# A change to a kernel

A Trainium2 kernel in raw Bass. Each change is traced through the code before it is run; then its result is given, and at the end why.

## The inputs

From the reference program:

~~~python
D_MODEL = 1024
BATCH = 1
SEQ = 512
DEPTH = 2
N_MIXERS = 2
CHUNK = 128
GMLP_WIDTH = D_MODEL
GMLP_GROUPS = 8
GMLP_GROUP_DIM = GMLP_WIDTH // GMLP_GROUPS
RWKV_HEAD = 64
RWKV_HEADS = D_MODEL // RWKV_HEAD
DECAY_LORA = 64
AAA_LORA = 64
MV_LORA = 32
GATE_LORA = 160
D_FF = 4 * D_MODEL
N_A = (DEPTH + 1) // 2
N_B = DEPTH // 2
N_VRES = max(N_B - 1, 0)
ALPHA = (2.0 * DEPTH) ** 0.25
BETA = (8.0 * DEPTH) ** -0.25
LN_EPS = 1e-5
GN_EPS = 64e-5
kernel_name = 'hybrid_gmlp_rwkv7_deepnorm_trunk'
~~~

The reference program's inputs, by name, type and shape:

~~~text
x: float32 [1, 512, 1024]
ln1_g: float32 [2, 1024]
ln1_b: float32 [2, 1024]
ln2_g: float32 [2, 1024]
ln2_b: float32 [2, 1024]
ffn_w1: float32 [2, 1024, 4096]
ffn_w2: float32 [2, 4096, 1024]
gm_w_in: float32 [1, 1024, 2048]
gm_vn_g: float32 [1, 1024]
gm_vn_b: float32 [1, 1024]
gm_ws: float32 [1, 8, 128, 128]
gm_bs: float32 [1, 8, 128]
gm_w_out: float32 [1, 1024, 1024]
rw_mu: float32 [1, 6, 1024]
rw_w_rkv: float32 [1, 3, 1024, 1024]
rw_w0: float32 [1, 1024]
rw_w1: float32 [1, 1024, 64]
rw_w2: float32 [1, 64, 1024]
rw_a0: float32 [1, 1024]
rw_a1: float32 [1, 1024, 64]
rw_a2: float32 [1, 64, 1024]
rw_g1: float32 [1, 1024, 160]
rw_g2: float32 [1, 160, 1024]
rw_k_k: float32 [1, 1024]
rw_k_a: float32 [1, 1024]
rw_r_k: float32 [1, 16, 64]
rw_gn_g: float32 [1, 1024]
rw_gn_b: float32 [1, 1024]
rw_w_o: float32 [1, 1024, 1024]
rw_v0: float32 [0, 1024]
rw_v1: float32 [0, 1024, 32]
rw_v2: float32 [0, 32, 1024]
~~~

## The kernel

This version passes the check below. Parts that the changes do not touch are left out, as marked.

~~~python
import math
from contextlib import ExitStack
import concourse.bass as bass
from concourse import mybir
P = 128
SLOTS = 4
LN_EPS = 1e-5
GN_EPS = 64e-5
BASE = 8
LEVELS = (8, 16)
Q = 32
ALU = mybir.AluOpType
# ... lines 13 to 25 left out
        self.i, self.t, self.half = i, i // 2, i % 2
    def nth(self, per_step, k):
        return self.i * per_step + k
# ... lines 29 to 32 left out
def trunk(nc, x, ln1_g, ln1_b, ln2_g, ln2_b, ffn_w1, ffn_w2, gm_w_in, gm_vn_g, gm_vn_b, gm_ws, gm_bs,
          gm_w_out, rw_mu, rw_w_rkv, rw_w0, rw_w1, rw_w2, rw_a0, rw_a1, rw_a2, rw_g1, rw_g2, rw_k_k,
          rw_k_a, rw_r_k, rw_gn_g, rw_gn_b, rw_w_o, out):
    _, S, D = x.shape
    depth, _, FF = ffn_w1.shape
    GROUPS = gm_ws.shape[1]
    TT, KT, FT = S // P, D // P, FF // P
    ALPHA = (2.0 * depth) ** 0.25
    HALF = D // 2
    HEADS, N = rw_r_k.shape[1:]
    LORA, GLORA = rw_w1.shape[2], rw_g1.shape[2]
    HH = HEADS // 2
# ... lines 45 to 50 stand in the diff
        return lambda k: v[k, :, c0:c0 + D]
    def columns(w):
        v = w.rearrange("(k p) (f c) -> f p k c", p=P, c=P)
        return lambda f: v[f]
    stream = [("v", "rows", KT, rows(gm_w_in[0], D)), ("u", "columns", KT, columns(gm_w_in[0][:, 0:D])),
              ("gm_out", "rows", KT, rows(gm_w_out[0])),
              ("up0", "columns", FT, columns(ffn_w1[0])), ("down0", "rows", FT, rows(ffn_w2[0])),
# ... lines 58 to 70 left out
    with ExitStack() as ctx:
# ... lines 72 to 87 left out
        a_hi = sb("a_hi", [P, SLOTS, S], F32R)
        a_lo = sb("a_lo", [P, SLOTS, S], F32R)
        PAD = 8
        xT = sb("xT", [P, KT, PAD + S])
        x_tok = sb("x_tok", [P, TT, D])
        xT_hi = sb("xT_hi", [P, KT, S], F32R)
        xT_lo = sb("xT_lo", [P, KT, S], F32R)
        big = sb("big", [P, FT, S])
        gains = sb("gains", [P, 2, D])
        ident = sb("ident", [P, P])
        relu = sb("relu", [P, 2, S])
# ... lines 99 to 103 left out
        uT = sb("uT", [P, KT, S], at=place["big"] + 16384)
        gatedT = sb("gatedT", [P, KT, S], at=place["big"] + 32768)
# ... lines 106 to 109 left out
        def over(name, shape):
            size = 4
            for n in shape[1:]:
                size *= n
            where, cursor[0] = cursor[0], cursor[0] + (size + 31) // 32 * 32
            assert cursor[0] <= cursor[1], name
            return sb(name, shape, at=where)
        cursor[:] = place["big"] + (FT * S - 4 * D) * 4, place["gains"]
        k_k, k_a, r_k = (over(name, [P, D]) for name in ("k_k", "k_a", "r_k"))
        start = over("start", [P, 2, PAIRS, P])
        cursor[:] = place["relu"], place["relu"] + 4 * D
        keep_before = over("keep_before", [P, 2, P])
        keep_block = over("keep_block", [P, P])
# ... lines 123 to 137 left out
        low_w = over("low_w", [LORA + 1, S])
        low_a = over("low_a", [LORA + 1, S])
        low_g = over("low_g", [P, S])
        low_gb = over("low_gb", [P, S])
        xxT = over("xxT", [P, KT, S])
        lora_mix = over("lora_mix", [P, 2, 3, S])
        mix = over("mix", [P, SLOTS, S])
        stage = over("stage", [P, 2, D])
        cursor[:] = place["xT_hi"], place["k_k"]
        early = over("early", [P, 2, 4, HALF])
        late = over("late", [P, 3, 2, HALF])
        SIG, AA, KK, RR = range(4)
# ... lines 150 to 153 left out
        turned4 = over("turned4", [P, 2, PAIRS, 4, P])
        p_prev0, p_inv0, p_mid0 = (sb(name, [P, HALF], at=place["turned4"] + (PAIRS * 4 * P + m * HALF) * 4)
                                   for m, name in enumerate(("p_prev0", "p_inv0", "p_mid0")))
        kkn, scratch, k_gain = (over(name, [P, HALF]) for name in ("kkn", "scratch", "k_gain"))
        block_n = over("block_n", [P, HH, BASE])
        xs, y_square, rk, bonus_v = (over(name, [P, HALF]) for name in ("xs", "y_square", "rk", "bonus_v"))
        yc = over("yc", [P, 2, HALF])
        cursor[:] = place["raw"] + D * 4, place["x_tok"]
        gram = over("gram", [P, 2, HH, 4, P])
        B_A, B_R, K_A, K_R = range(4)
        inverse = over("inverse", [P, 2, HH, 2 * Q])
        diag, in_block, grown, grown_t, left = (over(name, [P, HH, Q]) for name in
                                                ("diag", "in_block", "grown", "grown_t", "left"))
# ... lines 167 to 173 stand in the diff
        cursor[0] = cursor[1] - TT * D * 4
        y_tok = over("y_tok", [P, TT, D])
        yT = sb("yT", [P, KT, S], at=place["early"])
        gn = sb("gn", [P, 2, D], at=place["gains"])
        mu = sb("mu", [P, 6, KT])
        mu_rows = sb("mu_rows", [6 * KT, P])
        halves = sb("halves", [P, 2])
        select = sb("select", [P, BASE])
        decays = sb("decays", [P, 3, PAIRS, 2])
        passing = sb("passing", [P, PAIRS])
# ... lines 184 to 186 left out
        bank = [ctx.enter_context(nc.psum_tensor(f"bank{b}", [P, S], F32)) for b in range(8)]
# ... lines 188 to 210 left out
        cum_summed, lx_ready, exp_ready = sem("cum_summed"), sem("lx_ready"), sem("exp_ready")
# ... lines 212 to 214 left out
        gram_summed, gram_ready, base_ready = sem("gram_summed"), sem("gram_ready"), sem("base_ready")
        spread_ready, replicated, base_linked = sem("spread_ready"), sem("replicated"), sem("base_linked")
        diag_ready, level_ready, level_summed, left_ready, level_grown, corner_ready, placed = (
            sem("diag_ready"), sem("level_ready"), sem("level_summed"), sem("left_ready"), sem("level_grown"),
            sem("corner_ready"), sem("placed"))
# ... lines 220 to 223 left out
        mu_in, mu_turned, mu_ready = sem("mu_in"), sem("mu_turned"), sem("mu_ready")
        y_summed, s_summed = sem("y_summed"), sem("s_summed")
        yc_ready, yq_ready, yvar_ready, ystd_ready, yr_ready, bonus_ready = (
            sem("yc_ready"), sem("yq_ready"), sem("yvar_ready"), sem("ystd_ready"), sem("yr_ready"),
            sem("bonus_ready"))
        prep_linked, end_linked, pool_linked, rk_scaled = (
# ... lines 230 to 244 stand in the diff
            for i in range(STEPS):
                iteration(Step(i), Step(i - 1) if i else None, Step(i + 1) if i + 1 < STEPS else None,
                          Step(i - 2) if i > 1 else None)
        block = ctx.enter_context(nc.Block())
        @block.sync
        def _(sp):
# ... lines 251 to 258 left out
            def load_early(t, half):
                sp.dma_start(early[:, half, :, :],
# ... lines 261 to 267 left out
            for name, _, count, source in stream:
                if count == KT:
                    for i in range(count // SLOTS):
                        for j in range(SLOTS):
# ... lines 272 to 274 left out
                            if (name, i, j) == ("rw_out", 0, 1):
# ... lines 276 to 283 left out
                                for step in range(2, STEPS + 2):
                                    if step < STEPS:
# ... lines 286 to 291 left out
                                sp.wait_ge(y_summed, STEPS - 1)
# ... lines 293 to 339 left out
        def _(pool):
# ... lines 341 to 369 left out
            then(nc.gpsimd.memset(keep_block[:], 1.0))
            blocks = keep_block[:].rearrange("p (m c) -> p m c", c=BASE)
            keep(blocks, ALU.is_ge, [[-BASE, P // BASE], [0, BASE]], 0, 1)
            keep(blocks, ALU.is_ge, [[BASE, P // BASE], [0, BASE]], BASE - 1, -1)
            then(nc.gpsimd.memset(keep_near[:], 1.0))
            for m in range(P // Q):
                near = keep_near[quadrant(m), :].rearrange("p (m c) -> p m c", c=BASE)
                keep(near, ALU.is_ge, [[-BASE, Q // BASE], [0, BASE]], 0, 1)
                keep(near, ALU.is_ge, [[BASE, Q // BASE], [0, BASE]], BASE - 1, -1)
# ... lines 379 to 396 left out
            def level_of(q, level):
                pool.wait_ge(spread_ready, q.nth(1, 1))
                if q.i:
                    pool.wait_ge(level_summed, q.nth(6, 0) - 6 + 2 * level + 1)
                nc.gpsimd.tensor_tensor(level_m[level][:], diag[:],
                                        keep_level[level][:].unsqueeze(1).broadcast_to([P, HH, Q]), ALU.mult
# ... lines 403 to 411 left out
            def scale_k(n):
                now, gain = early[:, n.half], k_a[:, n.half * HALF:(n.half + 1) * HALF]
# ... lines 414 to 417 left out
                link(1, nc.gpsimd.tensor_tensor(k_gain[:], now[:, AA, :], gain, ALU.mult))
                if n.i == 0:
                    link(2, nc.gpsimd.tensor_tensor(k_gain[:], k_gain[:], gain, ALU.subtract))
                    pool.wait_ge(kk_scaled, n.nth(1, 1))
                    link(3, nc.gpsimd.tensor_tensor(k_gain[:], k_gain[:], now[:, KK, :], ALU.mult))
                    nc.gpsimd.tensor_tensor(now[:, KK, :], now[:, KK, :], k_gain[:], ALU.add).then_inc(k_ready, 1)
# ... lines 424 to 428 left out
                nc.gpsimd.tensor_tensor(now[:, KK, :], now[:, KK, :], k_gain[:], ALU.mult).then_inc(k_ready, 1)
            def bonus_terms(n):
                half, col = n.half, slice(n.half * HALF, (n.half + 1) * HALF)
# ... lines 432 to 435 left out
                nc.gpsimd.tensor_tensor(rk[:], early[:, half, RR, :], early[:, half, KK, :], ALU.mult
                                        ).then_inc(rk_scaled, 1)
                pool.wait_ge(rk_scaled, n.nth(1, 1))
                nc.gpsimd.tensor_tensor(rk[:], rk[:], r_k[:, col], ALU.mult).then_inc(rk_ready, 1)
                pool.wait_ge(rk_ready, n.nth(1, 1))
            def finish(s):
                half, col, now = s.half, slice(s.half * HALF, (s.half + 1) * HALF), yc[:, s.i % 2, :]
# ... lines 443 to 446 left out
                link(1, nc.gpsimd.tensor_tensor(now, now, gn[:, 0, col], ALU.mult))
                link(2, nc.gpsimd.tensor_tensor(now, now, gn[:, 1, col], ALU.add))
                pool.wait_ge(bonus_scaled, s.nth(1, 1))
                link(3, nc.gpsimd.tensor_tensor(now, now, bonus_v[:], ALU.add))
                pool.wait_ge(late_in[s.i % 3], s.loaded_late())
                nc.gpsimd.tensor_tensor(y_tok[:, s.t, col], now, late[:, s.i % 3, GG, :], ALU.mult
                                        ).then_inc(late_used, 1)
                pool.wait_ge(late_used, s.nth(1, 1))
            def iteration(q, s, n, before):
# ... lines 456 to 461 left out
                if n and before:
                    pool.wait_ge(gram_ready, n.nth(HH, 1))
# ... lines 464 to 468 left out
            then(nc.gpsimd.tensor_scalar(k_rest[:], k_a[:], -1.0, 1.0, ALU.mult, ALU.add))
# ... lines 470 to 475 left out
            finish(Step(STEPS - 2))
            pool.wait_ge(y_summed, STEPS)
            low_groups(first_slab["rw_out"] // SLOTS, SLABS // SLOTS)
        @block.scalar
        def _(act):
# ... lines 481 to 622 left out
            def square_kk(n):
                act.wait_ge(kk_scaled, n.nth(1, 1))
                nc.scalar.activation(scratch[:], kkn[:], ACT.Square).then_inc(kk_squared, 1)
            def norm_of(n):
                act.wait_ge(ss_ready, n.nth(1, 1))
                nc.scalar.activation(small[:, NORM, :], small[:, SQ, :], ACT.Sqrt).then_inc(norm_ready, 1)
            def decays_of(n):
# ... lines 630 to 636 stand in the diff
                nc.scalar.activation(mid[:], bank[cum][:], ACT.Exp).then_inc(exp_ready, 1)
            def turned_pairs(n):
                for p in range(PAIRS):
                    act.wait_ge(turned_summed, n.nth(PAIRS, p + 1))
                    nc.scalar.activation(turned4[:, n.half, p].rearrange("p a t -> p (a t)"), bank[gram_banks(n)[p]][:],
                                         ACT.Copy).then_inc(turned_ready, 1)
            products = ("key", "receptance", "value")
# ... lines 644 to 677 left out
            def copy_diagonal(q):
                act.wait_ge(gram_ready, q.nth(HH, PAIRS))
                if q.i:
                    act.wait_ge(level_ready, q.nth(2, 0))
                    act.wait_ge(spread_ready, q.nth(1, 0))
# ... lines 683 to 685 left out
            TOP, BOTTOM = slice(0, MID), slice(MID, P)
            def copy_xa(s):
# ... lines 688 to 691 left out
                nc.scalar.activation(xs[TOP, :], bank[X_BANK][TOP, :], ACT.Copy).then_inc(chain_copied, 1)
            def copy_ua(s):
                act.wait_ge(ua_summed, s.nth(1, 1))
                nc.scalar.activation(us[TOP, :], bank[U_BANK][TOP, :], ACT.Copy).then_inc(chain_copied, 1)
            def copy_xb(s):
                act.wait_ge(x_carried, s.nth(1, 1))
                nc.scalar.activation(xs[BOTTOM, :], bank[X_BANK][BOTTOM, :], ACT.Copy).then_inc(chain_copied, 1)
            def copy_ub(s):
                act.wait_ge(ub_summed, s.nth(1, 1))
                nc.scalar.activation(us[BOTTOM, :], bank[U_BANK][BOTTOM, :], ACT.Copy).then_inc(chain_copied, 1)
            def copy_left(q, level):
                act.wait_ge(level_summed, q.nth(6, 2 * level + 1))
                nc.scalar.activation(left[:].rearrange("p h c -> p (h c)"), bank[LEVEL][:, 0:HH * Q], ACT.Copy
                                     ).then_inc(left_ready, 1)
            def copy_corner(q):
# ... lines 707 to 710 left out
                for m in (0, 2):
                    nc.scalar.activation(inverse[quadrant(m), q.half, :, Q:2 * Q],
                                         bank[LEVEL][quadrant(m), HH * Q:].rearrange("p (h c) -> p h c", c=Q), ACT.Copy
                                         ).then_inc(corner_ready, 1)
            def square_y(s):
                act.wait_ge(yc_ready, s.nth(1, 1))
# ... lines 717 to 719 left out
            def scale_y(s):
                act.wait_ge(yr_ready, s.nth(1, 1))
                for h in range(HH):
                    now = of_head(yc[:, s.i % 2, :], h)
                    last = nc.scalar.activation(now, now, ACT.Copy, scale=small[:, YR, h:h + 1])
                last.then_inc(y_scaled, 1)
            def scale_bonus(s):
                act.wait_ge(late_in[s.i % 3], s.loaded_late())
                act.wait_ge(bonus_ready, s.nth(1, 1))
                if s.i:
                    act.wait_ge(late_used, s.i)
                for h in range(HH):
# ... lines 732 to 748 stand in the diff
            def iteration(q, s, n, before):
                copy_diagonal(q)
                if s:
                    copy_xa(s)
                if n:
                    square_kk(n)
                if before:
                    scale_bonus(before)
                if s:
                    copy_ua(s)
                if n:
                    decays_of(n)
# ... lines 761 to 782 stand in the diff
            scale_bonus(Step(STEPS - 2))
            scale_y(Step(STEPS - 2))
            def turned_y(t, h):
                act.wait_ge(y_turned[h], t + 1)
                nc.scalar.activation(yT[:, 4 * h:4 * h + 4, t * P:(t + 1) * P],
                                     bank[TURN_BANK[2 * t + h]][:].rearrange("p (k t) -> p k t", t=P), ACT.Copy
# ... lines 789 to 799 left out
            copy_ub(last_step)
            turned_y(3, 0)
            act.wait_ge(yT_ready[0], TT)
            act.wait_ge(y_summed, STEPS)
# ... lines 804 to 818 left out
            act.wait_ge(late_used, STEPS)
# ... lines 820 to 831 left out
        def _(dve):
# ... lines 833 to 852 left out
            def normalise(y, var_before, result, between=None):
# ... lines 854 to 863 left out
                then(nc.vector.scalar_tensor_tensor(y, y, mean_var[:, 0:1], gains[:, 0, :],
                                                    ALU.subtract, ALU.mult))
                nc.vector.scalar_tensor_tensor(y, y, rstd[:, 0:1], gains[:, 1, :],
                                               ALU.mult, ALU.add).then_inc(result, 1)
            def residual_norm(name, which, times, split=True):
                dve.wait_ge(gains_in, 32 * (which + 2))
                product = row_products.index(name)
                for t in range(TT):
# ... lines 872 to 875 left out
                    for h in range(2):
                        y = x_tok[:, t, h * HALF:(h + 1) * HALF]
                        last = done.inc(nc.vector.scalar_tensor_tensor(y, y, ALPHA, bank[2 * t + h][:],
                                                                       ALU.mult, ALU.add))
# ... lines 880 to 888 left out
            def low_x(t, times):
                for h in range(2):
                    k = slice(4 * h, 4 * h + 4)
# ... lines 892 to 896 left out
            def split_x(t, times):
                dve.wait_ge(xT_ready, times * 2 * TT + 2 * (t + 1))
                here = slice(t * P, (t + 1) * P)
                src = xT[:, :, PAD + t * P:PAD + (t + 1) * P]
                then(nc.vector.tensor_copy(xT_hi[:, :, here], src))
                for h in range(2):
                    k = slice(4 * h, 4 * h + 4)
# ... lines 904 to 915 left out
            for g in range(GROUPS):
# ... lines 917 to 919 left out
                nc.vector.tensor_tensor(chunk, bank[4 + g % 4][:].rearrange("p (c t) -> p c t", t=P),
                                        bs_all[:, g:g + 1, :].broadcast_to([P, TT, P]), ALU.add
                                        ).then_inc(gated, 1)
                dve.wait_ge(gated, 2 * g + 1)
                nc.vector.tensor_tensor(gatedT[:, g, :], gatedT[:, g, :], uT[:, g, :], ALU.mult
# ... lines 925 to 930 left out
            def mlp(layer, up_before):
                def square(i, j):
                    dve.wait_ge(bank_read, i * SLOTS + (up_before + j + 1))
                    nc.vector.tensor_tensor(big[:, i * SLOTS + j, :], relu[:, j % 2, :], relu[:, j % 2, :],
                                            ALU.mult).then_inc(squared, 1)
# ... lines 936 to 954 left out
            def mix_into(dst, k, m):
                return nc.vector.scalar_tensor_tensor(dst, xxT[:, k, :], mu[:, m, k:k + 1], xT[:, k, PAD:],
                                                      ALU.mult, ALU.add)
            for k in range(KT):
                dve.wait_ge(xT_ready, 3 * 2 * TT - (1 if k < KT // 2 else 0))
                then(nc.vector.tensor_tensor(xxT[:, k, :], xT[:, k, PAD - 1:PAD - 1 + S], xT[:, k, PAD:],
# ... lines 961 to 983 left out
            def per_head(k):
                return small[:, k, :].unsqueeze(2).broadcast_to([P, HH, N])
# ... lines 986 to 991 left out
            def scale_kk(n):
                dve.wait_ge(early_in[n.half], n.loaded())
                nc.vector.tensor_tensor(kkn[:], early[:, n.half, KK, :], k_k[:, n.half * HALF:(n.half + 1) * HALF],
                                        ALU.mult).then_inc(kk_scaled, 1)
# ... lines 996 to 998 left out
            def decay_before(n):
                dve.wait_ge(cum_summed, n.nth(1, 1))
                nc.vector.scalar_tensor_tensor(exponents(n)[0][:], early[:, n.half, SIG, :], -DECAY, bank[decay_banks(n)[0]][:],
                                               ALU.mult, ALU.add).then_inc(lx_ready, 1)
            def normalise_kk(n):
# ... lines 1004 to 1006 left out
                prep_link(n, 3, nc.vector.tensor_tensor(by_head(kkn[:]), by_head(kkn[:]), per_head(RNORM), ALU.mult))
            def scale_b(n):
                prep_link(n, 4, nc.vector.scalar_tensor_tensor(scratch[:], kkn[:], -1.0, early[:, n.half, AA, :],
                                                               ALU.mult, ALU.mult))
            def decay_ab(n):
                if n.i:
                    dve.wait_ge(turned_summed, n.nth(PAIRS, 0))
                dve.wait_ge(exp_ready, n.nth(4, 2))
                nc.vector.tensor_tensor(tok_ar[:, A_, :], kkn[:], exponents(n)[0][:], ALU.mult).then_inc(tok_ready, 1)
                dve.wait_ge(exp_ready, n.nth(4, 3))
# ... lines 1017 to 1027 stand in the diff
                dve.wait_ge(rk_ready, n.nth(1, 1))
                if n.i >= 4:
                    dve.wait_ge(late_used, n.i - 3)
                nc.vector.tensor_reduce(small[:, BONUS + n.i % 4, :], by_head(rk[:]), AX.X, ALU.add
                                        ).then_inc(bonus_ready, 1)
            def state_decay(s):
                if s.i + 2 >= STEPS:
                    return
                dve.wait_ge(exp_ready, 4 * (s.i + 2) + 1)
                if s.i:
                    dve.wait_ge(start_ready, s.i)
                nc.vector.tensor_tensor(passing[:], decays[:, s.i % 3, :, 1], decays[:, (s.i + 2) % 3, :, 0],
                                        ALU.mult).then_inc(passing_ready, 1)
            def centre_y(s):
# ... lines 1042 to 1045 left out
                end_link(s, 1, nc.vector.tensor_reduce(small[:, YSUM, :], by_head(bank[Y_BANK][:]), AX.X, ALU.add))
                end_link(s, 2, nc.vector.tensor_scalar(small[:, YSUM, :], small[:, YSUM, :], 1.0 / N, None, ALU.mult))
                if s.i >= 2:
                    dve.wait_ge(late_used, s.i - 1)
                nc.vector.tensor_tensor(by_head(yc[:, s.i % 2, :]), by_head(bank[Y_BANK][:]), per_head(YSUM), ALU.subtract
                                        ).then_inc(yc_ready, 1)
            def variance_y(s):
                dve.wait_ge(yq_ready, s.nth(1, 1))
                end_link(s, 3, nc.vector.tensor_reduce(small[:, YVAR, :], by_head(y_square[:]), AX.X, ALU.add))
                nc.vector.tensor_scalar(small[:, YVAR, :], small[:, YVAR, :], 1.0 / N, GN_EPS, ALU.mult, ALU.add
# ... lines 1056 to 1061 left out
            def all_heads(mask):
                return mask[:].unsqueeze(1).broadcast_to([P, HH, Q])
            LINKS = 1 + 2 * (BASE - 1) + 2
            def link(q, k, instruction):
                instruction.then_inc(base_linked, 1)
                dve.wait_ge(base_linked, q.nth(LINKS + len(LEVELS), k))
            def mask_grams(n, g):
                for b in range(PAIRS):
                    k = g * PAIRS + b
# ... lines 1071 to 1077 stand in the diff
                dve.wait_ge(diag_ready, q.nth(4, 4))
# ... lines 1079 to 1094 stand in the diff
                    dve.wait_ge(level_summed, q.nth(6, 0))
                    dve.wait_ge(placed, q.nth(4, 0))
                link(q, LINKS, nc.vector.tensor_tensor(
                    grown[:].rearrange("p h (m c) -> p h m c", c=BASE),
                    block_inv[:].unsqueeze(2).broadcast_to([P, HH, Q // BASE, BASE]),
                    keep_near[:].rearrange("p (m c) -> p m c", c=BASE).unsqueeze(1).broadcast_to([P, HH, Q // BASE, BASE]),
                    ALU.mult))
                nc.vector.transpose(grown_t[:].rearrange("p h c -> p (h c)"), grown[:].rearrange("p h c -> p (h c)")
                                    ).then_inc(base_ready, 1)
            def grow(q, level):
                dve.wait_ge(level_summed, q.nth(6, 2 * level + 2))
                flat = grown[:].rearrange("p h c -> p (h c)")
                link(q, LINKS + level + 1, nc.vector.tensor_tensor(flat, bank[LEVEL][:, HH * Q:], flat, ALU.add))
                nc.vector.transpose(grown_t[:].rearrange("p h c -> p (h c)"), flat).then_inc(level_grown, 1)
            def iteration(q, s, n, before):
# ... lines 1110 to 1119 left out
                grow(q, 0)
                if n:
                    normalise_kk(n)
                if before:
                    rstd_y(before)
                if n:
                    scale_b(n)
# ... lines 1127 to 1135 stand in the diff
                    mask_grams(n, 0)
                    mask_grams(n, 1)
            first_step, last_step = Step(0), Step(STEPS - 1)
            scale_kk(first_step)
            sum_kk(first_step)
            normalise_kk(first_step)
# ... lines 1142 to 1148 stand in the diff
            for c in range(BASE):
                here = select[:, c:c + 1].broadcast_to([P, HH])
                then(nc.vector.tensor_copy(terms[:, :, c, c], here))
                if c == 0:
                    then(nc.vector.tensor_copy(block_inv[:, :, 0], here))
            mask_grams(first_step, 1)
            steps(iteration)
            def low_y(k):
                low_of(k // SLOTS, k % SLOTS, first_act["rw_out"], lambda k: yT[:, k, :])
            variance_y(Step(STEPS - 2))
            rstd_y(Step(STEPS - 2))
            centre_y(last_step)
            half, col = last_step.half, slice(last_step.half * HALF, (last_step.half + 1) * HALF)
            dve.wait_ge(gn_in, 32)
            dve.wait_ge(late_used, STEPS - 1)
            then(nc.vector.tensor_tensor(by_head(bonus_v[:]), by_head(late[:, last_step.i % 3, VV, :]), per_head(BONUS + last_step.i % 4),
                                         ALU.mult))
# ... lines 1166 to 1169 left out
            dve.wait_ge(yr_ready, STEPS)
            then(nc.vector.tensor_tensor(by_head(yc[:, last_step.i % 2, :]), by_head(yc[:, last_step.i % 2, :]), per_head(YR), ALU.mult))
            then(nc.vector.tensor_tensor(yc[:, last_step.i % 2, :], yc[:, last_step.i % 2, :], gn[:, 0, col], ALU.mult))
            then(nc.vector.tensor_tensor(yc[:, last_step.i % 2, :], yc[:, last_step.i % 2, :], gn[:, 1, col], ALU.add))
            then(nc.vector.tensor_tensor(yc[:, last_step.i % 2, :], yc[:, last_step.i % 2, :], bonus_v[:], ALU.add))
            nc.vector.tensor_tensor(y_tok[:, TT - 1, col], yc[:, last_step.i % 2, :], late[:, last_step.i % 3, GG, :], ALU.mult).then_inc(late_used, 1)
# ... lines 1176 to 1181 left out
        def _(pe):
# ... lines 1183 to 1185 left out
            def row_tile(j, t, start, stop):
                tok = slice(t * P, (t + 1) * P)
# ... lines 1188 to 1231 left out
            def column_slab(i, j, n0, tokens=slice(0, S), used=True):
                pe.wait_ge(w_hi_ready, i * SLOTS + (n0 + j + 1))
                pe.wait_ge(w_lo_ready, i * SLOTS + (n0 + j + 1))
                for k in range(KT):
                    col = slice(k * P, (k + 1) * P)
# ... lines 1237 to 1292 left out
            def mlp(layer, norms, splits, up_before, turning):
                n0 = first_slab[f"up{layer}"]
                pe.wait_ge(xT_split, splits + TT)
                for f in range(SLOTS):
                    column_slab(0, f, n0, slice(0, 2 * P), False)
# ... lines 1298 to 1300 left out
                for f in range(SLOTS):
                    column_slab(0, f, n0, slice(2 * P, S))
# ... lines 1303 to 1313 left out
            for k in range(KT):
                for m, products in enumerate((((4, lw1[:, k, :], slice(0, LORA)),), ((5, la1[:, k, :], slice(P - LORA, P)),),
                                              ((6, lg1[:, k, :], slice(0, P)),
                                               (7, lg1b[:, k, :, :].rearrange("p c n -> p (c n)"), slice(0, P))))):
# ... lines 1318 to 1331 left out
            for u, (a, w) in enumerate(((low_w, lw2), (low_a, la2))):
                for t in range(TT):
                    if (u, t) == (0, 2):
                        pe.wait_ge(low_ready, 4)
                    for b in (2 * t, 2 * t + 1):
                        if u:
                            pe.wait_ge(proj_read, b + 1)
                        last = projection(u, a, w, b, slice(0, LORA + 1), True, True)
                    last.then_inc(bank_projected, 1)
            for t in range(0, TT, 2):
                for b in range(2 * t, 2 * t + COPIES):
                    pe.wait_ge(proj_read, 8 + b + 1)
                    projection(2, low_g, lg2, b, slice(0, P), True, False)
                for c in range(COPIES):
                    last = projection(2, low_gb, lg2b, 2 * t + c, slice(c * REST, (c + 1) * REST), False, True)
                    if c % 2:
                        last.then_inc(bank_projected, 1)
            def head(ap, h):
                return ap[:, h * N:(h + 1) * N]
            def log_decays(n):
                sig = early[:, n.half, SIG, :]
# ... lines 1353 to 1362 stand in the diff
                pe.wait_ge(tok_ready, n.nth(4, 2))
                for p in range(PAIRS):
                    c = slice(p * P, (p + 1) * P)
                    for a, source in ((A_, tok_ar[:, A_, c]), (B_, tok_bk[:, n.i % 3, 0, c])):
                        nc.tensor.transpose(bank[gram_banks(n)[p]][:, a * P:(a + 1) * P], source, ident[:])
            def turn_rk(n):
                pe.wait_ge(tok_ready, n.nth(4, 4))
                for p in range(PAIRS):
                    c = slice(p * P, (p + 1) * P)
                    for a, source in ((R_, tok_ar[:, R_, c]), (K_, tok_bk[:, n.i % 3, 1, c])):
                        last = nc.tensor.transpose(bank[gram_banks(n)[p]][:, a * P:(a + 1) * P], source, ident[:])
                    last.then_inc(turned_summed, 1)
            def interactions(n, g):
# ... lines 1376 to 1387 stand in the diff
                        if p % 2:
                            last.then_inc(gram_summed, 1)
            first_step = Step(0)
            def within_value(t, j):
                if (t, j) == (1, 0):
                    pe.wait_ge(masks_ready, 1)
                    pe.wait_ge(proj_read, 8 * 5 + 2)
                    log_decays(first_step)
                if (t, j) == (2, 1):
                    pe.wait_ge(proj_read, 8 * 5 + 4)
                    turn_ab(first_step)
                if (t, j) == (2, 3):
                    turn_rk(first_step)
                if (t, j) == (3, 1):
                    interactions(first_step, 0)
                if (t, j) == (3, 3):
                    interactions(first_step, 1)
            for u, name in enumerate(("key", "receptance", "value")):
                row_product(name, KT, None, lambda t: pe.wait_ge(proj_read, 8 * (u + 2) + 2 * t + 2),
                            between=within_value if name == "value" else None)
            def replicate(q):
# ... lines 1409 to 1416 stand in the diff
                        last = nc.tensor.matmul(out[quadrant(m), h * Q:(h + 1) * Q], a[quadrant(m), h, :],
                                                b[quadrant(m), h, :], start=True, stop=True)
                return last
            def level_left(q, level):
                if level == 0:
                    pe.wait_ge(base_ready, q.nth(1, 1))
                    pe.wait_ge(corner_ready, q.nth(2, 0))
                else:
                    pe.wait_ge(level_grown, q.nth(2, level))
                pe.wait_ge(level_ready, q.nth(2, level + 1))
                small_blocks(bank[LEVEL][:, 0:HH * Q], level_m[level], grown_t).then_inc(level_summed, 1)
            def level_right(q, level):
                pe.wait_ge(left_ready, q.nth(3, level + 1))
                small_blocks(bank[LEVEL][:, HH * Q:], left, grown).then_inc(level_summed, 1)
            def corner_left(q):
                pe.wait_ge(level_grown, q.nth(2, 2))
                for h in range(HH):
                    for m in (0, 2):
                        last = nc.tensor.matmul(bank[LEVEL][quadrant(m + 1), h * Q:(h + 1) * Q],
# ... lines 1436 to 1438 left out
            def corner_right(q):
                pe.wait_ge(left_ready, q.nth(3, 3))
                for h in range(HH):
                    for m in (0, 2):
                        last = nc.tensor.matmul(bank[LEVEL][quadrant(m), (HH + h) * Q:(HH + h + 1) * Q],
                                                left[quadrant(m + 1), h, :], grown[quadrant(m + 1), h, :],
                                                start=True, stop=True)
                last.then_inc(level_summed, 1)
            TOP, BOTTOM = slice(0, MID), slice(MID, P)
            def x_product(s):
                if s.i >= 2:
# ... lines 1450 to 1456 stand in the diff
                    for h in (2 * p, 2 * p + 1):
                        last = nc.tensor.matmul(head(bank[X_BANK], h), gram[:, s.half, h, K_A, :],
                                                head(late[:, s.i % 3, VV, :], h), start=False, stop=True,
                                                skip_group_check=True)
                last.then_inc(x_summed, 1)
            def u_top(s):
# ... lines 1463 to 1468 stand in the diff
                last.then_inc(ua_summed, 1)
            def x_carry(s):
                pe.wait_ge(chain_copied, s.nth(4, 2))
                for h in range(HH):
                    last = nc.tensor.matmul(head(bank[X_BANK], h)[BOTTOM, :], gram[TOP, s.half, h, B_A, BOTTOM],
                                            head(us, h)[TOP, :], start=False, stop=True, skip_group_check=True)
                last.then_inc(x_carried, 1)
            def u_bottom(s):
                pe.wait_ge(chain_copied, s.nth(4, 3))
                for h in range(HH):
                    last = nc.tensor.matmul(head(bank[U_BANK], h)[BOTTOM, :], inverse[BOTTOM, s.half, h, :],
                                            head(xs, h)[BOTTOM, :], start=True, stop=True)
                last.then_inc(ub_summed, 1)
            def state_change(s):
                if s.i + 2 >= STEPS:
                    return
                pe.wait_ge(chain_copied, s.nth(4, 4))
                for h in range(HH):
                    p, e = h // 2, h % 2
                    own = slice(e * N, (e + 1) * N)
                    nc.tensor.matmul(bank[ROWS][own, p * N:(p + 1) * N], ident[own, own], start[own, s.half, p, own],
                                     start=p == 0, stop=False, skip_group_check=True)
                for h in range(HH):
                    p, e = h // 2, h % 2
                    dst = bank[ROWS][e * N:(e + 1) * N, p * N:(p + 1) * N]
                    nc.tensor.matmul(dst, head(tok_bk[:, s.i % 3, 0, :], h), head(us, h), start=False, stop=False,
                                     skip_group_check=True)
                    last = nc.tensor.matmul(dst, head(tok_bk[:, s.i % 3, 1, :], h), head(late[:, s.i % 3, VV, :], h),
                                            start=False, stop=True, skip_group_check=True)
                last.then_inc(s_summed, 1)
# ... lines 1499 to 1504 stand in the diff
                    for h in (2 * p, 2 * p + 1):
                        nc.tensor.matmul(head(bank[Y_BANK], h), gram[:, s.half, h, K_R, :],
                                         head(late[:, s.i % 3, VV, :], h), start=False, stop=False,
                                         skip_group_check=True)
            def y_rest(s):
                pe.wait_ge(chain_copied, s.nth(4, 4))
                for h in range(HH):
                    last = nc.tensor.matmul(head(bank[Y_BANK], h), gram[:, s.half, h, B_R, :], head(us, h), start=False,
                                            stop=True, skip_group_check=True)
                last.then_inc(y_summed, 1)
            def iteration(q, s, n, before):
# ... lines 1516 to 1520 left out
                if s:
                    u_top(s)
                    y_known(s)
                    x_carry(s)
                level_left(q, 0)
                if s:
# ... lines 1527 to 1536 stand in the diff
                corner_left(q)
                if n:
                    turn_rk(n)
                corner_right(q)
                if n:
                    interactions(n, 0)
                    interactions(n, 1)
# ... lines 1544 to 1546 left out
            last_step = Step(STEPS - 1)
            def turn_y(t, h):
                pe.wait_ge(late_used, 2 * t + h + 1)
                for k in range(4):
                    last = nc.tensor.transpose(bank[TURN_BANK[2 * t + h]][:, k * P:(k + 1) * P],
# ... lines 1552 to 1554 left out
            pe.wait_ge(placed, 4 * STEPS)
            pe.wait_ge(corner_ready, 2 * STEPS)
# ... lines 1557 to 1568 left out
            y_rest(last_step)
# ... lines 1570 to 1602 left out
~~~

## The check

Each version is built for the chip and then run in the instruction-level simulator with its race detector on. The run must end, and the outputs must be finite and agree with the reference within bounds. A version can fail by a data race, a semaphore race, a deadlock, NaN or inf, wrong values, a read of memory that it has not written, or a refusal by the build. The simulator fills memory that was never written with NaN and refuses most reads of bytes that still belong to an earlier tile.

## Change 1, to the kernel above

~~~diff
--- before.py
+++ after.py
@@ -45,6 +45,8 @@
     PAIRS = HH // 2
     DECAY = -math.exp(-0.5)
     MID = P // 2
+    FAR = BASE - 1
+    ROW_COLS = HH * FAR * FAR
     assert (S, D, HALF) == (512, 1024, 512) and GROUPS == KT and HH * N == HALF
     def rows(w, c0=0):
         v = w.rearrange("(k p) n -> k p n", p=P)
@@ -167,7 +169,7 @@
         level_m = [over(f"level_m{b}", [P, HH, Q]) for b in LEVELS]
         block_inv = over("block_inv", [P, HH, BASE])
         terms = over("terms", [P, HH, BASE, BASE])
-        spread = over("spread", [P, BASE, HH, BASE])
+        spread = over("spread", [P, ROW_COLS])
         us, p_mid, p_inv, p_prev = (over(name, [P, HALF]) for name in ("us", "p_mid", "p_inv", "p_prev"))
         k_rest = over("k_rest", [P, D])
         assert cursor[0] <= cursor[1] - TT * D * 4
@@ -230,15 +232,19 @@
             sem("prep_linked"), sem("end_linked"), sem("pool_linked"), sem("rk_scaled"))
         y_turned, yT_ready = [sem("y_turned0"), sem("y_turned1")], [sem("yT_ready0"), sem("yT_ready1")]
         STEPS = 2 * TT
-        CUM, HALVES, X_BANK, U_BANK, Y_BANK, LEVEL, ROWS = 4, 5, 2, 3, 7, 0, 1
+        CUM, X_BANK, U_BANK, Y_BANK, LEVEL, ROWS = 4, 5, 6, 7, 0, 1
         GRAM = (2, 3, 5, 6)
-        def gram_banks(n):
-            return GRAM if n.i else (0, 1, 2, 3)
+        K_GRAM = (CUM, Y_BANK, 2, 3)
+        def gram_banks(n, g=0):
+            return (K_GRAM if g else GRAM) if n.i else (0, 1, 2, 3)
         def decay_banks(n):
-            return (CUM, HALVES) if n.i else (0, 1)
+            return (CUM, ROWS) if n.i else (0, 1)
+        def halves_at(n):
+            c = S - 2 * PAIRS if n.i else 0
+            return slice(c, c + 2 * PAIRS)
         def exponents(n):
             return (p_prev, p_inv, p_mid) if n.i else (p_prev0, p_inv0, p_mid0)
-        TURN_BANK = (0, 1, 4, 5, 6, 0, 1, 7)
+        TURN_BANK = (0, 1, 4, 2, 3, 0, 1, 7)
         def quadrant(m):
             return slice(Q * m, Q * (m + 1))
         def steps(iteration):
@@ -630,7 +636,7 @@
                 prev, inv, mid = exponents(n)
                 cum, halves_bank = decay_banks(n)
                 act.wait_ge(lx_ready, n.nth(1, 1))
-                nc.scalar.activation(decays[:, n.i % 3], bank[halves_bank][:, 0:2 * PAIRS].rearrange("p (a b) -> p a b", b=2),
+                nc.scalar.activation(decays[:, n.i % 3], bank[halves_bank][:, halves_at(n)].rearrange("p (a b) -> p a b", b=2),
                                      ACT.Exp).then_inc(exp_ready, 1)
                 nc.scalar.activation(prev[:], prev[:], ACT.Exp).then_inc(exp_ready, 1)
                 nc.scalar.activation(inv[:], bank[cum][:], ACT.Exp, scale=-1.0).then_inc(exp_ready, 1)
@@ -732,17 +738,18 @@
                     last = nc.scalar.activation(of_head(bonus_v, h), of_head(late[:, s.i % 3, VV, :], h), ACT.Copy,
                                                 scale=small[:, BONUS + s.i % 4, h:h + 1])
                 last.then_inc(bonus_scaled, 1)
-            def pass_state(s):
+            def pass_state(s, pairs):
                 if s.i + 2 >= STEPS:
                     return
                 act.wait_ge(passing_ready, s.nth(1, 1))
                 act.wait_ge(s_summed, s.nth(1, 1))
-                for p in range(PAIRS):
+                for p in pairs:
                     for e in range(2):
                         own = slice(e * N, (e + 1) * N)
                         last = nc.scalar.activation(start[own, s.half, p, own], bank[ROWS][own, p * N:(p + 1) * N],
                                                     ACT.Copy, scale=passing[own, p:p + 1])
-                last.then_inc(start_ready, 1)
+                if PAIRS - 1 in pairs:
+                    last.then_inc(start_ready, 1)
             def std_y(s):
                 act.wait_ge(yvar_ready, s.nth(1, 1))
                 nc.scalar.activation(small[:, YSTD, :], small[:, YVAR, :], ACT.Sqrt).then_inc(ystd_ready, 1)
@@ -761,22 +768,25 @@
                 if s:
                     copy_xb(s)
                 copy_left(q, 0)
+                if s:
+                    copy_ub(s)
                 if before:
                     std_y(before)
                 if n:
                     norm_of(n)
-                if s:
-                    copy_ub(s)
                 copy_left(q, 1)
                 if before:
                     scale_y(before)
+                if s:
+                    pass_state(s, range(0, PAIRS - 1))
                 copy_left(q, 2)
+                if s:
+                    pass_state(s, range(PAIRS - 1, PAIRS))
                 if n:
                     turned_pairs(n)
                 copy_corner(q)
                 if s:
                     square_y(s)
-                    pass_state(s)
             steps(iteration)
             last_step = Step(STEPS - 1)
             std_y(Step(STEPS - 2))
@@ -1017,11 +1027,13 @@
                 if n.i >= 3:
                     dve.wait_ge(s_summed, n.i - 2)
                 nc.vector.tensor_tensor(tok_bk[:, n.i % 3, 0, :], scratch[:], exponents(n)[1][:], ALU.mult).then_inc(tok_ready, 1)
-            def decay_kr(n):
+            def decay_k(n):
                 now = early[:, n.half]
                 dve.wait_ge(k_ready, n.nth(1, 1))
                 dve.wait_ge(exp_ready, n.nth(4, 3))
                 nc.vector.tensor_tensor(tok_bk[:, n.i % 3, 1, :], now[:, KK, :], exponents(n)[1][:], ALU.mult).then_inc(tok_ready, 1)
+            def decay_r(n):
+                now = early[:, n.half]
                 dve.wait_ge(exp_ready, n.nth(4, 4))
                 nc.vector.tensor_tensor(tok_ar[:, R_, :], now[:, RR, :], exponents(n)[2][:], ALU.mult).then_inc(tok_ready, 1)
             def sum_bonus(n):
@@ -1071,7 +1083,7 @@
                     h = b // 2 * 4 + b % 2
                     dve.wait_ge(gram_summed, n.nth(HH, k + 1))
                     nc.vector.tensor_tensor(gram[:, n.half, h:h + 3:2, 2 * g:2 * g + 2, :],
-                                            bank[gram_banks(n)[b]][:].rearrange("p (e a t) -> p e a t", e=2, a=2),
+                                            bank[gram_banks(n, g)[b]][:].rearrange("p (e a t) -> p e a t", e=2, a=2),
                                             keep_before[:].unsqueeze(1).broadcast_to([P, 2, 2, P]),
                                             ALU.mult).then_inc(gram_ready, 1)
             def spread_rows(q):
@@ -1079,16 +1091,16 @@
                 link(q, 1, nc.vector.tensor_tensor(in_block[:], diag[:], all_heads(keep_near), ALU.mult))
                 link(q, 2, nc.vector.tensor_reduce(
                     block_n[:], in_block[:].rearrange("p h (m c) -> p h c m", c=BASE), AX.X, ALU.add))
-                nc.vector.tensor_tensor(spread[:].rearrange("p j h c -> p j (h c)"),
-                                        block_n[:].rearrange("p h c -> p (h c)").unsqueeze(1).broadcast_to([P, BASE, HH * BASE]),
-                                        select[:].unsqueeze(2).broadcast_to([P, BASE, HH * BASE]), ALU.mult
-                                        ).then_inc(spread_ready, 1)
+                nc.vector.tensor_tensor(spread[:].rearrange("p (j h c) -> p j h c", j=FAR, h=HH),
+                                        block_n[:, :, 1:].unsqueeze(1).broadcast_to([P, FAR, HH, FAR]),
+                                        select[:, 0:FAR].unsqueeze(2).unsqueeze(3).broadcast_to([P, FAR, HH, FAR]),
+                                        ALU.mult).then_inc(spread_ready, 1)
             def invert_blocks(q):
                 dve.wait_ge(replicated, q.nth(1, 1))
-                block_rows = bank[ROWS][:].rearrange("p (j h c) -> p h j c", j=BASE, h=HH)
+                block_rows = bank[ROWS][:, 0:ROW_COLS].rearrange("p (j h c) -> p h j c", j=FAR, h=HH)
                 for c in range(1, BASE):
                     link(q, 2 * c + 1, nc.vector.tensor_tensor(terms[:, :, c, 0:c], block_inv[:, :, 0:c],
-                                                               block_rows[:, :, 0:c, c], ALU.mult))
+                                                               block_rows[:, :, 0:c, c - 1], ALU.mult))
                     link(q, 2 * c + 2, nc.vector.tensor_reduce(block_inv[:, :, c:c + 1], terms[:, :, c, 0:c + 1],
                                                                AX.X, ALU.add))
                 if q.i:
@@ -1127,9 +1139,11 @@
                     decay_ab(n)
                 if s:
                     state_decay(s)
+                if n:
+                    decay_k(n)
                 grow(q, 1)
                 if n:
-                    decay_kr(n)
+                    decay_r(n)
                 if s:
                     centre_y(s)
                 if n:
@@ -1142,7 +1156,8 @@
             scale_b(first_step)
             decay_before(first_step)
             decay_ab(first_step)
-            decay_kr(first_step)
+            decay_k(first_step)
+            decay_r(first_step)
             mask_grams(first_step, 0)
             dve.wait_ge(slab_used, first_slab["rw_out"])
             then(nc.vector.tensor_reduce(select[:], ident[:].rearrange("p (m j) -> p j m", j=BASE), AX.X, ALU.add))
@@ -1353,10 +1368,13 @@
                 cum, halves_bank = decay_banks(n)
                 pe.wait_ge(early_in[n.half], n.loaded())
                 if n.i:
-                    pe.wait_ge(gram_ready, n.nth(HH, 0))
+                    pe.wait_ge(gram_ready, n.nth(HH, 0) - (HH - 5 if n.i > 1 else 0))
+                if n.i > 2:
+                    pe.wait_ge(start_ready, n.i - 2)
                 nc.tensor.matmul(bank[cum][:], cumulate[:], sig, start=True, stop=True)
                 for p in range(PAIRS):
-                    last = nc.tensor.matmul(bank[halves_bank][:, 2 * p:2 * p + 2], sig[:, p * P:(p + 1) * P],
+                    c = halves_at(n).start + 2 * p
+                    last = nc.tensor.matmul(bank[halves_bank][:, c:c + 2], sig[:, p * P:(p + 1) * P],
                                             halves[:], start=True, stop=True)
                 last.then_inc(cum_summed, 1)
             def turn_ab(n):
@@ -1376,12 +1394,16 @@
                 for p in range(PAIRS):
                     for e in range(2):
                         b = p // 2 * 2 + e
-                        if g:
-                            pe.wait_ge(gram_ready, n.nth(HH, b + 1))
-                        else:
+                        if g and not n.i:
+                            pe.wait_ge(gram_ready, b + 1)
+                        elif g and b >= 2:
+                            pe.wait_ge(gram_ready, n.nth(HH, b - 1))
+                        elif g and b == 1 and n.i >= 2:
+                            pe.wait_ge(yc_ready, n.i - 1)
+                        elif not g:
                             pe.wait_ge(turned_ready, n.nth(PAIRS, max(b, p) + 1))
                         r = slice(e * N, (e + 1) * N)
-                        last = nc.tensor.matmul(bank[gram_banks(n)[b]][:, p % 2 * 2 * P:(p % 2 + 1) * 2 * P],
+                        last = nc.tensor.matmul(bank[gram_banks(n, g)[b]][:, p % 2 * 2 * P:(p % 2 + 1) * 2 * P],
                                                 turned4[r, n.half, p, (B_, K_)[g], :],
                                                 turned4[r, n.half, p, 0:2, :].rearrange("p a t -> p (a t)"),
                                                 start=True, stop=True)
@@ -1409,8 +1431,8 @@
                 pe.wait_ge(spread_ready, q.nth(1, 1))
                 if q.i >= 2:
                     pe.wait_ge(start_ready, q.i - 1)
-                nc.tensor.matmul(bank[ROWS][:], keep_block[:], spread[:].rearrange("p j h c -> p (j h c)"),
-                                 start=True, stop=True).then_inc(replicated, 1)
+                nc.tensor.matmul(bank[ROWS][:, 0:ROW_COLS], keep_block[:], spread[:], start=True, stop=True
+                                 ).then_inc(replicated, 1)
             def small_blocks(out, a, b):
                 for h in range(HH):
                     for m in range(P // Q):
@@ -1450,7 +1472,7 @@
                     pe.wait_ge(start_ready, s.i - 1)
                 pe.wait_ge(late_in[s.i % 3], s.loaded_late())
                 if s.i + 1 < STEPS:
-                    pe.wait_ge(gram_ready, HH * (s.i + 1) + 6)
+                    pe.wait_ge(gram_ready, HH * (s.i + 1) + 3)
                 for p in range(PAIRS):
                     nc.tensor.matmul(bank[X_BANK][:, p * P:(p + 1) * P], turned4[:, s.half, p, A_, :], start[:, s.half, p, :],
                                      start=p == 0, stop=False, skip_group_check=True)
@@ -1463,6 +1485,8 @@
                 pe.wait_ge(chain_copied, s.nth(4, 1))
                 pe.wait_ge(placed, s.nth(4, 4))
                 pe.wait_ge(corner_ready, s.nth(2, 2))
+                if s.i + 1 < STEPS:
+                    pe.wait_ge(gram_ready, HH * (s.i + 1) + 4)
                 for h in range(HH):
                     last = nc.tensor.matmul(head(bank[U_BANK], h)[TOP, :], inverse[TOP, s.half, h, :], head(xs, h)[TOP, :],
                                             start=True, stop=True)
@@ -1499,6 +1523,8 @@
             def y_known(s):
                 if s.i:
                     pe.wait_ge(yc_ready, s.i)
+                if s.i + 1 < STEPS:
+                    pe.wait_ge(gram_ready, HH * (s.i + 1) + 6)
                 for p in range(PAIRS):
                     nc.tensor.matmul(bank[Y_BANK][:, p * P:(p + 1) * P], turned4[:, s.half, p, R_, :], start[:, s.half, p, :],
                                      start=p == 0, stop=False, skip_group_check=True)
@@ -1527,10 +1553,10 @@
                     u_bottom(s)
                 level_right(q, 0)
                 if s:
-                    y_rest(s)
+                    state_change(s)
                 level_left(q, 1)
                 if s:
-                    state_change(s)
+                    y_rest(s)
                 level_right(q, 1)
                 if n:
                     turn_ab(n)
~~~

### Trace

1. Hunks, in order.
- `FAR = 7`, `ROW_COLS = 8*7*7 = 392`; `spread` shrinks to [P, 392].
- Banks: CUM 4, X 5, U 6, Y 7, LEVEL 0, ROWS 1; `K_GRAM = (4, 7, 2, 3)`; for n.i > 0 the halves move to bank 1, columns 504:512; `TURN_BANK` = (0,1,4,2,3,0,1,7).
- `decays_of` reads bank 1 at `halves_at(n)`.
- `pass_state` splits into pairs 0..2 and pair 3; `start_ready` rises on the second.
- ScalarE iteration: `copy_ub` earlier, `pass_state` around `copy_left(q, 2)`.
- `decay_kr` splits into `decay_k`, `decay_r` (`tok_ready`).
- `mask_grams` reads `gram_banks(n, g)`.
- `spread_rows`, `invert_blocks`: 7-wide layout, column `c - 1`.
- VectorE iteration and prologue call the split functions.
- `log_decays`: `gram_ready` wait lowered, `start_ready` wait added, halves into bank 1.
- `interactions`: new waits and banks for g = 1.
- `replicate` writes bank 1, 0:392.
- `x_product`, `u_top`, `y_known`: `gram_ready` offsets 3, 4, 6.
- TensorE iteration swaps `state_change` and `y_rest`.

2. Layout of `spread`. HH = 8, PAIRS = 4, STEPS = 8. `block_n[:, :, 1:]` is [P, 8, 7], broadcast to [P, 7, 8, 7]: three free dims, all SBUF. Old read `block_rows[:, :, 0:c, c]`, c = 1..7, needs j in 0..6 and columns 1..7; new column index `c - 1` maps to old column c. Values match, and 392 fp32 columns fit one bank. 392 ≤ 504, so rows and halves are disjoint in address.

3. `gram_ready` numbering. `mask_grams` increments once per k = 4g + b, so step n gives 8n+1..8n+8, reading banks 2, 3, 5, 6, 4, 7, 2, 3 for n > 0.
- `x_product(s)` writes bank 5 after 8(s+1)+3: the bank 5 read. Closed.
- `u_top(s)` writes bank 6 after +4; `y_known(s)` writes bank 7 after +6. Both match.
- `log_decays(n)` writes bank 4: `n.nth(8,0) - 3` = 8(n-1)+5, the bank 4 read of step n-1 (n=2: 13; n=7: 53). For n=1 it waits 8, all of step 0. Consistent.

4. `interactions(n, 1)`, n > 0. b = 2, 3 write banks 2, 3 after 8n+1, 8n+2, the g = 0 reads. b = 0 writes bank 4 without a wait: its readers are the `decays_of(n)` Exps and `decay_before(n)`; `turn_rk(n)` waits `tok_ready` 4n+4, from `decay_r`, which waits `exp_ready` 4n+4. b = 1 writes bank 7 after `yc_ready >= n.i - 1`: in that iteration s = n-2, and `centre_y(s)` raises the count to s+1 = n-1. For n=1 no s exists. These waits hold.

5. `turn_ab(n)` overwrites banks 2, 3, 5, 6. It waits `tok_ready` 4n+2 from `decay_ab(n)`, which VectorE issues after `mask_grams(n-1, 1)` and after the linked chain of `invert_blocks`. Banks 5, 6 were last read by `copy_xb(s)`, `copy_ub(s)`; `state_change(s)` or `y_rest(s)` waits `chain_copied` 4s+4 earlier in the TensorE queue. Nothing open there.

6. Bank 1 now has a new ScalarE reader. In iteration q, n = q+1, `decays_of(n)` reads bank 1, all 128 partitions, after `lx_ready`, which follows `cum_summed` through `decay_before(n)`. Other users in the same iteration: `replicate(q)` (TensorE write, 0:392), `invert_blocks(q)` (VectorE, seven reads of `block_rows`), `state_change(s)` (TensorE write, 0:256), `pass_state(s)`. The Trainium skill, "PSUM — Partial Sum Buffer", states that two engines on the same bank and quadrant at once collide even at disjoint columns and even read against read. Question: is the Exp read ordered against each?

7. Exp read against `invert_blocks(q)`. The ScalarE side waits only `lx_ready`. The VectorE side waits `replicated` and `base_linked`; no `exp_ready` wait appears in `invert_blocks`, and the first one on VectorE is in `decay_ab(n)`, after `grow(q, 0)`. The order therefore depends on where `decay_before(n)` stands, and VectorE lines 1110 to 1119 and TensorE lines 1516 to 1520 are left out.
- If `decay_before(n)` follows `invert_blocks(q)`, the links have completed every bank 1 read before `lx_ready` rises: ordered.
- If it precedes, the Exp read overlaps the VectorE reads or the `replicate(q)` write.
The added wait `start_ready >= n.i - 2` in `log_decays(n)` equals q-1, the same value that `replicate(q)` waits; it adds something only when `log_decays(n)` is issued before `replicate(q)`. That shows intent on order, not a closing wait.

8. TensorE halves write against `invert_blocks(q)`. `log_decays(n)` waits `early_in`, `gram_ready` 8q+5 and `start_ready`; none follows the reads of `invert_blocks(q)`. It sits before `u_top(s)`. Issued before `replicate(q)`, it completes first, since matmuls complete in program order per the Trainium skill, "TensorE: Matmul & The Clock Gate". Then `replicate(q)`, waiting only `spread_ready` and `start_ready` in the printed lines, writes bank 1 once `spread_rows(q)` ends. `spread_rows` waits `diag_ready` from `copy_diagonal(q)`, which ScalarE issues before `decays_of(n)`; nothing carries `exp_ready` to it. Issued after `replicate(q)`, the halves write is unordered with the VectorE reads, which start on `replicated`, if `decay_before(n)` follows `invert_blocks(q)`. One arrangement remains safe: `log_decays`, `replicate`, then `decay_before` behind `invert_blocks`.

9. Exp read against `state_change(s)`. It waits `chain_copied >= 4s+4` from `copy_ub(s)`, issued on ScalarE after `decays_of(n)`, `copy_xb`, `copy_left`. No semaphore links the Exp to it, only the strict FIFO queue with three further activations between. The VectorE reads of `invert_blocks(q)` are covered by `base_ready` in `level_left(q, 0)`. Accumulation bits: `start=p == 0` clears the bank per quadrant pair, and no `start=True` lands in bank 1 inside that group, so the sums stay right.

10. Previous iteration. `pass_state(q-2)` reads bank 1; `start_ready` rises on the last copy of pair 3, FIFO behind pairs 0..2. n=3 waits 1, n=7 waits 5, and `pass_state` runs for s = 0..5: reachable. For n=1 the halves follow step 0's bank 1 reads through `gram_ready` 8.

11. Deadlock check. `pass_state(s)` needs `s_summed` from `state_change(s)`, now before `level_left(q, 1)`, and `passing_ready` from `state_decay(s)`, before `grow(q, 1)`, needing `exp_ready` 4n+1. `decay_k` before `grow(q, 1)` needs `k_ready` from GpSimd, whose iteration is mostly left out; its visible wait concerns `gram_ready`. `decay_ab` waits `s_summed >= n-2`, from the previous iteration. `tok_ready` keeps four increments in the same order. No cycle shows.

12. Tail. `turn_y` entries 3, 4 use banks 2, 3, last read by `mask_grams(7, 1)`, long before; banks 5, 6 are avoided while the last chain runs. Entry 2 uses bank 4, unchanged.

13. Weighing. Indices, counts and bank reassignments close line by line. The riskiest new access is the Exp read of bank 1, columns 504:512. No printed wait orders it against `invert_blocks(q)`, nor, at q = 0, against `replicate(q)`; it closes only if `decay_before(n)` follows the base chain, raising `lx_ready` after the linked reads. In the printed order `normalise_kk` comes after `grow(q, 0)`, and `decays_of` sits after `copy_ua(s)`, which leaves that placement plausible. The addresses are also disjoint. The forecast is a pass, with a bank 1 conflict as the first fault otherwise.

Verdict before the run: it passes the check (chance of passing: 56 in 100).

### Result

The version failed with a data race.

~~~text
PsumBankConflict: PSUM bank conflict (core 0): Activation READ(bank1) and the earlier PE WRITE(bank1) both use PSUM bank 1, partitions 0-31, and nothing orders them: the earlier instruction is PE instruction #3028 and engine Activation is only synchronized with PE instructions through #3027.
Prior Instruction I-6772 :  PE Matmult wait:S[spread_ready]>=1 out=[dt.float32@bank1_set:[[512, 128], [1, 392]]] in=[dt.float32@spread_126_set:[[392, 128], [1, 392]], dt.float32@keep_block_77_set:[[128, 128], [1, 128]]] start_tensor_calc=True stop_tensor_calc=True tile_size=(128, 128) tile_position=(0, 0)  update:S[replicated]++1
Current Instruction I-1759 : ACT Activation wait:S[lx_ready]>=2 out=[dt.float32@decays_139_set+8:[[24, 128], [1, 8]]] in=[dt.float32@bank1_set+504:[[512, 128], [1, 8]], 0, 1, 0] func=ActivationFunctionType.Exp  update:S[exp_ready]++1
~~~

## Trying a fix

Step 7: Activation I-1759, `decays_of` at n = 1 behind `lx_ready` 2, reads bank 1 at 504; PE matmul #3028 (I-6772) is `replicate(0)`. Synchronization reaches only #3027. Waiting for `base_ready` covers `invert_blocks` too; holding `replicate` would likely deadlock through `copy_ua`.

~~~diff
--- before.py
+++ after.py
@@ -637,4 +637,6 @@
                 cum, halves_bank = decay_banks(n)
                 act.wait_ge(lx_ready, n.nth(1, 1))
+                if n.i:
+                    act.wait_ge(base_ready, n.i)
                 nc.scalar.activation(decays[:, n.i % 3], bank[halves_bank][:, halves_at(n)].rearrange("p (a b) -> p a b", b=2),
                                      ACT.Exp).then_inc(exp_ready, 1)
~~~

With q = n - 1, `base_ready >= n.i` follows `replicated` and every linked bank 1 read, while columns 504:512 keep the halves. `invert_blocks(q)` waits only for earlier work and `replicate(q)`, so no cycle shows, though VectorE and GpSimd lines are left out. `state_change(s)` remains behind `copy_ub(s)`, issued after the Exps. The main risks are a hidden conflict in the moved banks 4 to 7 or a late `k_ready` holding `decay_k`. Chance of passing: 77 in 100.

The patched version passed the check.

The run confirms that the added wait closes the reported conflict without a deadlock; it was not run on a chip. The patch cures the fault. It gives up an overlap: for n > 0 all four Exps of `decays_of(n)` now stand behind `base_ready`, though only the first reads bank 1. The refused alternative, holding `replicate`, rests on a guess at where left-out lines place it; no run tested that. The order of the halves write of `log_decays(n)` against the reads of `invert_blocks(q)` (step 8) rests on left-out lines; the passing run reports no fault there.

## Why change 1 failed

The Trainium skill, "PSUM — Partial Sum Buffer", decides it: two engines on one bank and quadrant collide even at disjoint columns. It reports status 1004 and mostly wrong reads, so a chip is harmed whenever the two overlap (not run). Before the change, the Exp for n.i > 0 read `HALVES`, bank 5, a bank that `replicate` never writes.

The trace in hindsight. Step 7 named the overlap with `replicate(q)`, and step 8 found that it waits "only `spread_ready` and `start_ready`" in the printed lines. Step 13 agreed that "No printed wait orders it", then forecast a pass because placing `decay_before(n)` behind `invert_blocks` was "plausible". The two printed orders that step 13 cited do not fix that placement, and the message rules it out: `invert_blocks` waits on `replicated`, so a `decay_before(n)` behind it would have ordered ScalarE after the `replicate` matmul as well. The patched version supplies that order with `base_ready`. The printed waits of `replicate` (no `exp_ready`) and of `decays_of` (no `replicated`) left the conflict open, and the verdict should have followed them.

"The addresses are also disjoint" in step 13 is true, but by the rule quoted in step 6 it gives no protection.

Step 9 miscounts. Five activations lie between the bank 1 Exp and `copy_ub`, not three: three Exps, `copy_xb` and `copy_left(q, 0)`. The patched version keeps that order and passed with it.

To carry over. When a change packs a small result into spare columns of a PSUM bank that is already in use, pair its writer and its reader with every access by another engine to that bank in the same 32-partition quadrants, and find for each pair a chain of semaphores and queue order. Disjoint columns give no protection, and a pair with no chain in the code counts as a conflict.
